# A change to a kernel

A Trainium2 kernel in raw Bass. Each change is traced through the code before it is run; then its result is given, and at the end why.

## The inputs

From the reference program:

~~~python
D_MODEL = 1024
BATCH = 1
SEQ = 512
DEPTH = 1
N_META = 16
CHUNK = 64
N_PAD = CHUNK - N_META
GLA_HEADS = 4
GLA_DK = 128
GLA_DV = 256
GLA_KEY = GLA_HEADS * GLA_DK
GLA_VAL = GLA_HEADS * GLA_DV
GATE_RANK = 16
GATE_TAU = 16.0
SSM_WIDTH = D_MODEL
SSM_GROUP = 16
SSM_GROUPS = SSM_WIDTH // SSM_GROUP
SSM_STATE = 64
D_FF = 4 * D_MODEL
EPS = 1e-6
Q_END = GLA_KEY
K_END = Q_END + GLA_KEY
V_END = K_END + GLA_VAL
R_END = V_END + GLA_VAL
A_END = R_END + GATE_RANK
U_END = A_END + SSM_WIDTH
G1_END = U_END + D_MODEL
IN_WIDTH = G1_END + D_MODEL
N_HEADS = 8
QK_NOPE_DIM = 64
QK_ROPE_DIM = 32
V_HEAD_DIM = 64
Q_LORA_RANK = 384
KV_LORA_RANK = 256
ROPE_BASE = 10000.0
Q_BLOCK = 128
QK_DIM = QK_NOPE_DIM + QK_ROPE_DIM
ATTN_WIDTH = N_HEADS * V_HEAD_DIM
CONV_CHANNELS = 512
CONV_KERNEL = 31
N_GROUPS = 4
EXPERTS_PER_GROUP = 8
TOP_K_IN_GROUP = 2
D_EXPERT = 128
IN_COLS = Q_LORA_RANK + KV_LORA_RANK + QK_ROPE_DIM + 2 * CONV_CHANNELS + 2 * D_MODEL
def setup_inputs(seed=0):
    out = dict(first_inputs(seed))
    for name, value in second_inputs(seed + 1).items():
        if name != "x":
            out[name + "_2"] = value
    return out
def setup_inputs(seed=0):
    import zlib
    import numpy as np
    out = dict(_drawn_inputs(seed))
    spreads = {}
    factors = {'a_re': 8.0,
     'b_re': 3.301,
     'b_im': 3.365,
     'c_re': 3.314,
     'c_im': 3.359,
     'b_glu': 4.515,
     'ada_b_2': 5.447,
     'norm1_g_2': 8.0,
     'norm2_g_2': 8.0,
     'q_norm_g_2': 8.0,
     'w_uq_2': 4.716,
     'kv_norm_g_2': 8.0,
     'conv_b_2': 8.0,
     'conv_ln_g_2': 8.0,
     'conv_ln_b_2': 8.0,
     'router_group_b_2': 8.0,
     'router_expert_b_2': 8.0,
     'final_norm_g_2': 2.754}
    for name, (base, spread) in spreads.items():
        noise = np.random.default_rng([zlib.crc32(name.encode()), seed]).standard_normal(out[name].shape)
        drawn = base * np.exp(spread * noise) if base else spread * noise
        out[name] = __import__('jax').numpy.asarray(drawn.astype(out[name].dtype))
    for name, factor in factors.items():
        out[name] = (out[name] * factor).astype(out[name].dtype)
    return out
~~~

## The kernel

This version passes the check below. Parts that the changes do not touch are left out, as marked.

~~~python
from contextlib import ExitStack
import math
import numpy as np
import concourse.bass as bass
from concourse import mybir
F32 = mybir.dt.float32
I32 = mybir.dt.int32
U32 = mybir.dt.uint32
F32R = mybir.dt.float32r
BF16 = mybir.dt.bfloat16
ALU = mybir.AluOpType
ACT = mybir.ActivationFunctionType
# ... lines 13 to 36 left out
PLAN = ([("k", i) for i in range(2)] + [("v", i) for i in range(4)] + [("q", i) for i in range(2)]
# ... lines 38 to 68 left out
UNIT = {p: n for n, p in enumerate(PLAN)}
# ... lines 70 to 79 left out
    def sig(self, *names):
        self.n += 1
        for name in names:
            self.table[name] = (self.sem, self.n)
        return self.sem, 1
    def own(self):
        return self.sem, self.n
    def end(self, *name):
        self.table[name] = (self.sem, self.n)
    def wait_ge(self, sem, value):
        if value > self.met.get(sem.name, 0):
            self.g.wait_ge(sem, value)
            self.met[sem.name] = value
class Banks:
    def __init__(self, banks):
        self.banks, self.place = banks, {}
# ... lines 96 to 100 left out
        before = self.tenant.get(i)
# ... lines 102 to 105 left out
    def close(self, *tile):
        self.open.discard(tile)
        i = self.place[tile]
        self.order.remove(i)
        self.order.append(i)
    def at(self, *tile):
        return self.banks[self.place[tile]][:, :]
def program(nc, W, wmoe, mcst, vecs, cst, xT, wal, wgu, bc, rw, posr, posc, xslot, yslot, prep, bbar, ushuf, yshuf, out):
    ctx = ExitStack()
    with ctx:
        MUL, ADD, SUB, MAX = ALU.mult, ALU.add, ALU.subtract, ALU.max
        def semaphore(name):
# ... lines 118 to 124 left out
        res_landed = [semaphore(f"res_landed{i}") for i in range(2)]
# ... lines 126 to 141 left out
        def at(*name):
            if not counted:
                return values.get(name, (pe_done, 0))
            return values[name]
# ... lines 146 to 149 left out
        banks = Banks([ctx.enter_context(nc.psum_tensor(f"bank{i}", [128, 512], F32)) for i in range(8)])
# ... lines 151 to 165 left out
        def vec(name):
            o, n = VOFF[name]
            return vt[:, o:o + n]
# ... lines 169 to 191 left out
        own = tile("own_group", 4744, 8)
# ... lines 193 to 206 left out
        mh, ml, gtmp = tile("m_high", 0, 8, 512, dt=F32R), tile("m_low", 29712, 8, 512, dt=F32R), tile("glu_tmp", 13312, 4, 512)
        X, nrm, Z = tile("x", 4096, 8, 512), tile("norm_tmp", 8192, 4, 512), tile("z", 10240, 8, 512)
# ... lines 209 to 211 left out
        hh, hl = tile("h_high", 0, 8, 512, dt=F32R), tile("h_low", 14336, 8, 512, dt=F32R)
        fh, fl, adab = tile("f_high", 18432, 16, 512, dt=F32R), tile("f_low", 26624, 16, 512, dt=F32R), tile("ada_sum", 34816, 2048)
        cact = small[:, 0:8]
        ada = [adat[:, 8 * k:8 * k + 8] for k in range(6)]
# ... lines 216 to 259 left out
        TK, TC = (slice(0, 256), slice(256, 512)), (slice(0, 2), slice(2, 4))
# ... lines 261 to 295 left out
        def tensor(g):
            p = Tally(g, pe_done, values)
            banks.begin()
            def fresh(*tile_):
                b, before = banks.take(*tile_)
                if before:
                    p.wait_ge(*at("free", *before))
                return b
            def mm(o, l, r, first, last_):
                return g.matmul(o, l, r, start=first, stop=last_, skip_group_check=True)
            def three(o, wh, wl, xh, xl, first, last_):
                mm(o, wh, xh, first, False)
                mm(o, wh, xl, False, False)
                return mm(o, wl, xh, False, last_)
            def weights(n, nk, size):
                return [wst[:, side(n), z, 0:size].rearrange("p (k m) -> p k m", k=nk) for z in range(2)]
            def linear(name, i, cuts, nk=8, size=2048, each=None, beside=None, after=None):
                n = UNIT[name, i]
                wh, wl = weights(n, nk, size)
                per = size // nk // 128
                p.wait_ge(*at("low", n))
                if each and i == 0:
                    grown = [(j, tag, xh, xl, fresh(name, j, tag)[:, 0:xh.shape[2]]) for j in range(per) for tag, xh, xl in cuts]
                    for k in range(nk):
                        p.wait_ge(*at(each, k))
                        for j, tag, xh, xl, b in grown:
                            m = slice(128 * j, 128 * j + 128)
                            t = three(b, wh[:, k, m], wl[:, k, m], xh[:, k, :], xl[:, k, :], k == 0, k == nk - 1)
                            if k == nk - 1:
                                t.then_inc(*p.sig((name, j, tag), ("used", n)))
                        if beside and k:
                            beside(k - 1)
                    for j, tag, *_ in grown:
                        banks.close(name, j, tag)
                    if beside:
                        beside(nk - 1)
                    return
                for j in range(per):
                    m = slice(128 * j, 128 * j + 128)
                    for tag, xh, xl in cuts:
                        b = fresh(name, per * i + j, tag)[:, 0:xh.shape[2]]
                        for k in range(nk):
                            t = three(b, wh[:, k, m], wl[:, k, m], xh[:, k, :], xl[:, k, :], k == 0, k == nk - 1)
                            if k == nk - 1:
                                t.then_inc(*p.sig((name, per * i + j, tag), ("used", n)))
                            if after:
                                after(nk * j + k)
                        banks.close(name, per * i + j, tag)
# ... lines 344 to 362 left out
            for half in range(2):
                for kg in range(2):
                    n = UNIT["v", 2 * half + kg]
                    wh, wl = weights(n, 4, 2048)
# ... lines 367 to 522 left out
            for i in range(4):
                linear("glua", i, [(0, gh, gl)])
                linear("glub", i, [(0, gh, gl)])
                if i in (1, 2):
                    linear("zs", i + 1, xr)
            p.end("end", "glu", "pe")
            def sum_by_token(name, x, k=7, first=0):
                b = fresh(name) if k == first else banks.at(name)
                p.wait_ge(*at(name, "square", k))
                for m in range(4):
                    t = mm(b[:, m:m + 1], x[:, 128 * m:128 * m + 128], ones[:, 0:1], k == first and m == 0, k == 7)
                t.then_inc(*p.sig((name,), (name, "summed", k)))
                if k == 7:
                    banks.close(name)
            def spread_scale(name):
                b = fresh(name, "scale")
                p.wait_ge(*at("inverse", name))
                for m in range(4):
                    t = mm(b[:, 128 * m:128 * m + 128], rt4[:, m:m + 1].to_broadcast([128, 128]), ident, True, True)
                t.then_inc(*p.sig((name, "scale")))
                banks.close(name, "scale")
            def sum_half(name, z, x, first=True, last=True):
                b = fresh(name, z) if first else banks.at(name, z)
                for m in range(2):
                    t = mm(b[:, m:m + 1], x[:, 128 * m:128 * m + 128], ones[:, 0:1], first and m == 0, last)
                t.then_inc(*p.sig((name, z)))
                if last:
                    banks.close(name, z)
            def spread_half(name, z):
                b = fresh(name, "scale", z)
                p.wait_ge(*at("inverse", name, z))
                for m in range(2):
                    t = mm(b[:, 128 * m:128 * m + 128], rt4[:, 2 * z + m:2 * z + m + 1].to_broadcast([128, 128]), ident, True, True)
                t.then_inc(*p.sig((name, "scale", z)))
                banks.close(name, "scale", z)
            def in_halves(name, xh, xl, rows, beside):
                for z in range(2):
                    for i in range(2):
                        n = UNIT[name, i]
                        wh, wl = weights(n, 8, 2048)
                        p.wait_ge(*at("low", n))
                        grown = [fresh(name, 2 * i + j, z)[:, 0:256] for j in range(2)]
                        for k in range(8):
                            p.wait_ge(*at(rows, k, z))
                            for j in range(2):
                                m = slice(128 * j, 128 * j + 128)
                                t = three(grown[j], wh[:, k, m], wl[:, k, m], xh[:, k, TK[z]], xl[:, k, TK[z]], k == 0, k == 7)
                                if k == 7:
                                    t.then_inc(*p.sig((name, 2 * i + j, z), ("used", n)))
# ... lines 572 to 582 stand in the diff
                    t = mm(b[:, j:j + 1], adab[:, 128 * j:128 * j + 128], ones[:, 0:1], True, True)
                    if j == 15:
# ... lines 585 to 596 stand in the diff
                            for m in range(4):
                                t = mm(b[:, m:m + 1], x2[:, 128 * m:128 * m + 128], ones[:, 0:1], m == 0, m == 3)
                            t.then_inc(*p.sig(("ffn_pre",)))
                            banks.close("ffn_pre")
                        if (hf, i) == (1, 7):
                            p.end("end", "f1", "pe")
                    else:
                        c, kg = (i - 8) // 2, (i - 8) % 2
                        n = UNIT["f2", 8 * hf + i - 8]
                        wh, wl = weights(n, 8, 2048)
                        p.wait_ge(*at("low", n))
                        p.wait_ge(*at("f_split", 16 * hf + 8 * kg + 7))
                        for j in range(2):
                            b = fresh("f2", hf, 2 * c + j) if kg == 0 else banks.at("f2", hf, 2 * c + j)
                            for k in range(8):
                                t = three(b, wh[:, k, 128 * j:128 * j + 128], wl[:, k, 128 * j:128 * j + 128],
                                          fh[:, 8 * kg + k, :], fl[:, 8 * kg + k, :], kg == 0 and k == 0, kg == 1 and k == 7)
                                if k == 7:
                                    t.then_inc(*p.sig(("f2", hf, 2 * c + j), ("used", n), ("f_read", hf)))
                                if column:
                                    column(8 * j + k)
                            if kg:
                                banks.close("f2", hf, 2 * c + j)
                    n = UNIT["f1", 8 * hf + i] if i < 8 else UNIT["f2", 8 * hf + i - 8]
                    column = None
                    if PLAN[n + 1][0] == "ada" and PLAN[n + 1][1] % 8 == 7:
                        p.wait_ge(*at("ada_sum", PLAN[n + 1][1]))
                        column = modulation(PLAN[n + 1][1] // 8)
            def row_sum(k, z):
                p.wait_ge(*at("attn_pre", "square", k, z))
                sum_half("attn_pre", z, mt[:, k, TK[z]], k == 0, k == 7)
            for z in range(2):
                for kg in range(2):
                    n = UNIT["f2", 14 + kg]
                    wh, wl = weights(n, 8, 2048)
                    p.wait_ge(*at("low", n))
                    if (z, kg) == (1, 0):
                        p.wait_ge(*at("ada_sum", 23))
                        column = modulation(2)
                    for j in range(2):
                        b = fresh("f2", 1, 6 + j, z) if kg == 0 else banks.at("f2", 1, 6 + j, z)
                        for k in range(8):
                            t = three(b[:, 0:256], wh[:, k, 128 * j:128 * j + 128], wl[:, k, 128 * j:128 * j + 128],
                                      fh[:, 8 * kg + k, TK[z]], fl[:, 8 * kg + k, TK[z]], kg == 0 and k == 0, kg == 1 and k == 7)
                            if k == 7:
                                t.then_inc(*p.sig(("f2", 1, 6 + j, z), ("used", n), ("f_read", 1)))
# ... lines 643 to 648 left out
                        if (z, kg, j) == (1, 0, 0):
                            p.wait_ge(*at("ffn_post", "square", 7, 0))
# ... lines 651 to 657 left out
            def second_half(z, i, k):
                if (z, i, k) == (0, 0, 3):
                    p.wait_ge(*at("ffn_post", "square", 7, 1))
# ... lines 661 to 694 left out
            wh, wl = weights(nkv, 2, 2048)
            p.wait_ge(*at("low", nkv))
# ... lines 697 to 714 left out
            for m in range(4):
# ... lines 716 to 719 left out
                t.then_inc(*p.sig(("v2", m), ("used", nkv)))
# ... lines 721 to 904 left out
        def scalar(g):
# ... lines 906 to 911 left out
            def next_high(name, i):
                k = ORDER[UNIT[name, i]] + 1
                if k < len(SPL):
                    high(SPL[k])
# ... lines 916 to 1052 left out
            def spread(cb):
# ... lines 1054 to 1058 left out
                for k in range(2):
                    for e in range(2):
                        r = slice(64 * e, 64 * e + 64)
                        x = BB[r, k, 64 * cb:64 * cb + 64].rearrange("p (q h) -> p q h", q=4)
                        g.activation(BZ2[r, :, 128 * k + e:128 * k + e + 121:8], x, ACT.Copy, scale=1.0 - 2 * k).then_inc(*a.sig(("b_spread", cb)))
            def moduli(cb):
                if cb > 1:
                    a.wait_ge(*at("scanned", cb - 2))
                g.activation(RHO[:, cb % 2, :, 1:65], rho8[:, 4 * cb:4 * cb + 4].unsqueeze(2).to_broadcast([128, 4, 64]), ACT.Copy).then_inc(
                    *a.sig(("moduli", cb)))
            def weights_turned(cb):
                for k in range(2):
                    a.wait_ge(*at("gt", cb, k))
                    g.activation(GT[:, cb % 2, k, :], banks.at("gt", cb, k), ACT.Copy).then_inc(*a.sig(("free", "gt", cb, k), ("g_turned", cb, k)))
            def toeplitz(cb):
# ... lines 1074 to 1077 left out
                for k in range(8):
                    g.activation(o[:, :, k], banks.at("kt", cb)[:, 0:128], ACT.Copy, scale=own[:, k:k + 1]).then_inc(
                        *a.sig(("free", "kt", cb), ("toeplitz", cb)))
            def across_out(cb):
# ... lines 1082 to 1084 left out
                for e in range(2):
                    a.wait_ge(*at("across", cb, e))
                    g.activation(YA[z][:, e::2, :], banks.at("across", cb, e)[:, 0:256].rearrange("p (q c) -> p q c", q=4), ACT.Copy).then_inc(
# ... lines 1088 to 1090 left out
            def gelu_square(cb):
                a.wait_ge(*at("y", cb))
                g.activation(YB[cb % 2], U[:, cb, :, 2:66], ACT.Square, scale=math.sqrt(0.044715)).then_inc(*a.sig(("gelu_square", cb)))
# ... lines 1094 to 1123 left out
            def mixed_high(lo):
                for k in range(lo, lo + 4):
                    g.activation(in_chunks(gh[:, k, :]), by_token(k), ACT.Copy).then_inc(*a.sig(("g_high", k)))
# ... lines 1127 to 1130 left out
            for i in range(1, 4):
# ... lines 1132 to 1136 left out
                if i == 2:
                    a.wait_ge(*at("end", "ssm", "dve"))
                    a.wait_ge(*at("r_gated", 7))
                    for k in range(8):
                        g.activation(oh[:, k, :], O[:, k, :], ACT.Copy).then_inc(*a.sig(("o_high", k)))
# ... lines 1142 to 1152 left out
            for i in range(4):
                next_high("glua", i)
                next_high("glub", i)
                for j in (2 * i, 2 * i + 1):
# ... lines 1157 to 1164 left out
                    g.activation(mh[:, j, :], SZ[:, j, :], ACT.Copy).then_inc(*a.sig(("m_high", j)))
                if i in (1, 2):
                    next_high("zs", i + 1)
                    for j in (2 * i + 2, 2 * i + 3):
                        a.wait_ge(*at("zs", j, 0))
                        a.wait_ge(*at("glua_out", j - 4))
                        g.activation(sgz[j % 4], banks.at("zs", j, 0), ACT.Sigmoid).then_inc(*a.sig(("free", "zs", j, 0), ("zs_out", j)))
            a.end("end", "glu", "act")
            def square(name, k, x):
                if k > 2:
                    a.wait_ge(*at(name, "summed", k - 3))
                g.activation(nrm[:, k % 3, :], x, ACT.Square).then_inc(*a.sig((name, "square", k)))
            def square_half(name, j, z, x):
                a.wait_ge(*at(name, "added", j - 2))
                g.activation(nrm[:, j % 2, TK[z]], x, ACT.Square).then_inc(*a.sig((name, "to_add", j, z)))
            def square_to_add(name, j, x):
                if j > 2:
                    a.wait_ge(*at(name, "added", j - 2))
                g.activation(nrm[:, 2, :] if j == 0 else nrm[:, j % 2, :], x, ACT.Square).then_inc(*a.sig((name, "to_add", j)))
            def root_table():
                g.activation(small[:, 40:41], eps, ACT.Sqrt).then_inc(*a.sig())
            def root_half(name, z):
                a.wait_ge(*at(name, z))
                g.activation(rt4[:, TC[z]], banks.at(name, z)[:, 0:2], ACT.Sqrt, scale=1.0 / 1024, bias=eps).then_inc(*a.sig(("free", name, z), ("root", name, z)))
            def root_by_token(name):
                a.wait_ge(*at(name))
                g.activation(rt4, banks.at(name)[:, 0:4], ACT.Sqrt, scale=1.0 / 1024, bias=eps).then_inc(*a.sig(("free", name), ("root", name)))
# ... lines 1192 to 1216 stand in the diff
                        if hf:
                            a.wait_ge(*at("f_read", 0))
                        g.activation(fh[:, j % 16, :], nrm[:, 2 * z, :], ACT.Square).then_inc(*a.sig(("f_high", j)))
                for i in range(8 - hf):
                    next_high("f2", 8 * hf + i)
                    if i % 2 == 0:
                        continue
                    for j in (i - 1, i):
                        if hf == 0:
                            if j == 0:
                                a.wait_ge(*at("ffn_pre", "x_summed", 7))
                            a.wait_ge(*at("f2", 0, j))
                            g.activation(Z[:, j, :], banks.at("f2", 0, j), ACT.Copy).then_inc(*a.sig(("free", "f2", 0, j), ("f2_half", j)))
                        else:
                            a.wait_ge(*at("f2_out", j))
                            square_to_add("ffn_post", j, Z[:, j, :])
                    if hf and i == 5:
                        root_table()
            def last_square(j, z):
                a.wait_ge(*at("f2_out", j, z))
                square_half("ffn_post", j, z, Z[:, j, TK[z]])
# ... lines 1238 to 1240 left out
            def x_squares(z):
                for k in range(8):
                    a.wait_ge(*at("attn_pre", "x", k, z))
                    a.wait_ge(*at("end", "f1", "pe"))
                    g.activation(mt[:, k, TK[z]], X[:, k, TK[z]], ACT.Square).then_inc(*a.sig(("attn_pre", "square", k, z)))
            def h_high(k, z):
                a.wait_ge(*at("h2_value", k, z))
                g.activation(hh2[:, k, TK[z]], mt[:, k, TK[z]], ACT.Identity, bias=ada[0][:, k:k + 1]).then_inc(*a.sig(("h2_high", k, z)))
            def conv_rows(i, z):
                for j in (2 * i, 2 * i + 1):
                    a.wait_ge(*at("cin", j, z))
                    g.activation(CA[:, j, TK[z]], banks.at("cin", j, z)[:, 0:256], ACT.Copy).then_inc(*a.sig(("free", "cin", j, z), ("cin_out", j)))
# ... lines 1253 to 1258 left out
            root_half("attn_pre", 0)
# ... lines 1260 to 1289 left out
            for i in range(3):
                next_high("lat", i)
                for j in (2 * i, 2 * i + 1):
                    if j < 5:
                        a.wait_ge(*at("lat", j, 0))
                        g.activation(LAT[:, j, :], banks.at("lat", j, 0), ACT.Copy).then_inc(*a.sig(("free", "lat", j, 0), ("lat_out", j)))
            sqs = [acc[:, 0, :], acc[:, 1, :], nrm[:, 0, :], nrm[:, 1, :], nrm[:, 2, :]]
            for k in range(5):
                a.wait_ge(*at("lat_out", k))
                g.activation(sqs[k], LAT[:, k, :], ACT.Square).then_inc(*a.sig(("lat_square", k)))
# ... lines 1300 to 1305 left out
            for name, lo, n, h in (("q_ms", 0, 3, qlh), ("kv_ms", 3, 2, kvh)):
# ... lines 1307 to 1311 left out
                for k in range(n):
                    a.wait_ge(*at("lat_value", lo + k))
                    g.activation(h[:, k, :], LAT[:, lo + k, :], ACT.Copy).then_inc(*a.sig(("lat_high", lo + k)))
# ... lines 1315 to 1321 left out
            for i in range(2):
                next_high("uq", i)
                for h in range(4 * i, 4 * i + 4):
                    j, e = 4 * i + 2 + (h % 4) // 2, h % 2
                    a.wait_ge(*at("uq", j, 0))
                    g.activation(QH[0:64, h, :], banks.at("uq", j, 0)[64 * e:64 * e + 64, :], ACT.Copy).then_inc(
                        *a.sig(("free", "uq", j, 0), ("nope_ready",)))
            next_high("kv", 0)
            for h in range(8):
                a.wait_ge(*at("kh", h // 2))
                g.activation(KH[0:64, h, :], banks.at("kh", h // 2)[64 * (h % 2):64 * (h % 2) + 64, :], ACT.Copy).then_inc(
# ... lines 1333 to 1339 left out
            def probs_out(h):
                for kb in range(4):
# ... lines 1342 to 1344 left out
                    g.activation(PT[4 * (h % 2) + kb], banks.at("pt", h, kb), ACT.Copy).then_inc(*a.sig(("free", "pt", h, kb), ("probs_t", h)))
# ... lines 1346 to 1487 left out
        def low(t, g, n):
            t.wait_ge(*at("high", n))
            hi = wst[:, side(n), 0, :].bitcast(F32)
            g.tensor_tensor(wst[:, side(n), 1, :], ringt[:, n % RING, :], hi, SUB).then_inc(*t.sig(("low", n), ("released", n)))
        def vector(g):
            v = Tally(g, dve_done, values)
            def next_low(name, i):
                k = ORDER[UNIT[name, i]] + 1
                if k < len(SPL) and SPL[k] not in POOL_LOW:
                    low(v, g, SPL[k])
# ... lines 1498 to 1785 left out
            def scan(cb):
# ... lines 1787 to 1794 left out
                g.tensor_tensor(t[2], s[0], e[:, 1], MUL).then_inc(*v.sig(("free", "sx", cb, 0)))
                v.wait_ge(*at("sx", cb, 1))
                g.tensor_tensor(t[1], s[1], e[:, 1], MUL).then_inc(*v.sig())
                g.tensor_tensor(t[3], s[1], e[:, 0], MUL).then_inc(*v.sig(("free", "sx", cb, 1)))
                v.wait_ge(*v.own())
                g.tensor_tensor(Zs[:, 0, :], tr[:, 0, :], tr[:, 1, :], ADD).then_inc(*v.sig())
                g.tensor_tensor(Zs[:, 1, :], tr[:, 2, :], tr[:, 3, :], SUB).then_inc(*v.sig())
# ... lines 1802 to 1819 left out
                g.tensor_tensor(SX[:, z, 1, :], flat[:, 256:512], flat[:, 768:1024], SUB).then_inc(*v.sig(("states", cb)))
# ... lines 1821 to 1864 left out
            for k in range(8):
                v.wait_ge(*at("o_high", k))
                g.tensor_tensor(ol[:, k, :], O[:, k, :], oh[:, k, :].bitcast(F32), SUB).then_inc(*v.sig(("o_split", k)))
            for k in range(8):
                v.wait_ge(*at("g_high", k))
                v.wait_ge(*v.own())
                g.tensor_tensor(in_chunks(gl[:, k, :]), by_token(k), in_chunks(gh[:, k, :].bitcast(F32)), SUB).then_inc(*v.sig(("g_split", k)))
            next_low("zs", 1)
            for i in range(4):
                next_low("og", i)
# ... lines 1875 to 1879 left out
            for i in range(4):
                next_low("glua", i)
# ... lines 1882 to 1886 left out
                next_low("glub", i)
                for j in (2 * i, 2 * i + 1):
# ... lines 1889 to 1895 left out
                    g.tensor_tensor(ml[:, j, :], SZ[:, j, :], mh[:, j, :].bitcast(F32), SUB).then_inc(*v.sig(("m_split", j)))
                if i in (1, 2):
                    next_low("zs", i + 1)
            v.end("end", "glu", "dve")
            def sums(name, j):
                if j:
                    v.wait_ge(*at(name, "to_add", j))
                    g.tensor_tensor(nrm[:, 2, :], nrm[:, 2, :], nrm[:, j % 2, :], ADD).then_inc(*v.sig((name, "added", j), (name, "square", j)))
                    v.wait_ge(*v.own())
            def sums_half(name, j, z):
                if j:
                    v.wait_ge(*at(name, "to_add", j, z))
                    g.tensor_tensor(nrm[:, 2, TK[z]], nrm[:, 2, TK[z]], nrm[:, j % 2, TK[z]], ADD).then_inc(
                        *v.sig((name, "added", j, z), (name, "added", j), (name, "square", 7, z)))
                    v.wait_ge(*v.own())
            def inverse_half(name, z, times=None):
                v.wait_ge(*at("root", name, z))
                g.reciprocal(rt4[:, TC[z]], rt4[:, TC[z]]).then_inc(*v.sig(*([] if times is not None else [("inverse", name, z)])))
                if times is not None:
                    v.wait_ge(*v.own())
                    g.tensor_tensor(rt4[:, TC[z]], rt4[:, TC[z]], times[:, TC[z]], MUL).then_inc(*v.sig(("inverse", name, z)))
            def residual_half(name, after, z, gain, then=None, beside=None):
                scale = banks.at(after, "scale", z)[:, 0:256]
                v.wait_ge(*at(after, "scale", z))
                for k in range(10):
                    if k < 8:
                        if name == "ffn_pre" and z == 0 and k % 4 == 0:
                            v.wait_ge(res_landed[k // 4], 16)
                        if name == "ffn_pre":
                            v.wait_ge(*at("wo_out", k) if k < 4 else at("wo_out", k, z))
                        v.wait_ge(*v.own())
                        g.scalar_tensor_tensor(out=Z[:, k, TK[z]], in0=Z[:, k, TK[z]], scalar=gain[:, k:k + 1], in1=scale, op0=MUL, op1=MUL).then_inc(
                            *v.sig((name, "z", k, z), ("free", after, "scale", z)))
                        if k % 2 == 0:
                            v.wait_ge(*v.own())
                            g.tensor_tensor(X[:, k, TK[z]], X[:, k, TK[z]], Z[:, k, TK[z]], ADD).then_inc(*v.sig((name, "x", k, z)))
                    if then and k > 1:
                        then(k - 2)
                    if beside:
                        beside(k)
            def inverse_by_token(name, times=None):
                v.wait_ge(*at("root", name))
                g.reciprocal(rt4, rt4).then_inc(*v.sig(*([] if times is not None else [("inverse", name)])))
# ... lines 1939 to 1975 stand in the diff
            def ada_begin(n):
                q, k = PLAN[n][1] // 8, PLAN[n][1] % 8
                u = ringt[:, n % RING, :]
                v.wait_ge(*landed(n))
                if k == 0:
                    if q:
                        v.wait_ge(*at("ada", q - 1))
                    g.tensor_scalar(adab, u, cact[:, 0:1], None, MUL).then_inc(*v.sig(("released", n)))
                else:
                    v.wait_ge(*at("ada_sum", PLAN[n][1] - 1))
                    g.scalar_tensor_tensor(out=adab, in0=u, scalar=cact[:, k:k + 1], in1=adab, op0=MUL, op1=ADD).then_inc(*v.sig(("released", n)))
                v.end("ada_sum", PLAN[n][1])
            def ada_end(n):
                q = PLAN[n][1] // 8
# ... lines 1990 to 2002 stand in the diff
                        break
                    if hf or i:
                        next_low(*PLAN[n])
                    if i < 8:
                        for j in (2 * (8 * hf + i), 2 * (8 * hf + i) + 1):
                            r, s = nrm[:, 2 * (j % 2), :], nrm[:, 2 * (j % 2) + 1, :]
                            v.wait_ge(*at("f1", j, 0))
                            g.tensor_scalar(r, banks.at("f1", j, 0), 0.0, None, MAX).then_inc(
                                *v.sig(("free", "f1", j, 0), ("relu", j)))
# ... lines 2012 to 2014 left out
                            v.wait_ge(*at("f_high", j))
                            g.tensor_tensor(fl[:, j % 16, :], s, fh[:, j % 16, :].bitcast(F32), SUB).then_inc(*v.sig(("f_split", j)))
                        if (hf, i) == (1, 1):
                            v.wait_ge(*at("ffn_pre"))
                            g.tensor_scalar(rx, banks.at("ffn_pre")[:, 0:4], 1.0 / 1024, eps, MUL, ADD).then_inc(*v.sig(("free", "ffn_pre")))
                            v.wait_ge(*v.own())
                            g.reciprocal(rx, rx).then_inc(*v.sig())
                    elif i % 2 and hf and i < 15:
                        for j in (i - 9, i - 8):
                            v.wait_ge(*at("f2", 1, j))
                            v.wait_ge(*at("f2_half", j))
                            g.tensor_tensor(Z[:, j, :], Z[:, j, :], banks.at("f2", 1, j), ADD).then_inc(*v.sig(("free", "f2", 1, j), ("f2_out", j)))
                            sums("ffn_post", j)
                    if summed:
                        ada_end(summed)
                        if beside:
                            ada_begin(n + 1)
                    summed = n + 1 if beside and PLAN[n + 1][1] % 8 == 7 else None
            def last_row(j, z):
                v.wait_ge(*at("f2", 1, j, z))
                v.wait_ge(*at("f2_half", j))
                g.tensor_tensor(Z[:, j, TK[z]], Z[:, j, TK[z]], banks.at("f2", 1, j, z)[:, 0:256], ADD).then_inc(
# ... lines 2037 to 2042 left out
            def h_value(k, z):
                v.wait_ge(*at("attn_pre", "x", k, z))
                g.scalar_tensor_tensor(out=mt[:, k, TK[z]], in0=X[:, k, TK[z]], scalar=g1[:, k:k + 1], in1=banks.at("attn_pre", "scale", z)[:, 0:256],
                                       op0=MUL, op1=MUL).then_inc(*v.sig(("h2_value", k, z), ("free", "attn_pre", "scale", z)))
            def h_split(k, z):
                v.wait_ge(*at("h2_high", k, z))
                g.scalar_tensor_tensor(out=hl2[:, k, TK[z]], in0=mt[:, k, TK[z]], scalar=ada[0][:, k:k + 1], in1=hh2[:, k, TK[z]].bitcast(F32),
                                       op0=ADD, op1=SUB).then_inc(*v.sig(("h2_split", k, z), ("h2_split", k)))
# ... lines 2051 to 2070 left out
            for gs, name, sc in ((g1, "norm1_g_2", ada[1]), (g2, "norm2_g_2", ada[4])):
                g.tensor_scalar(gs, sc, 1.0, None, ADD).then_inc(*v.sig())
                v.wait_ge(*v.own())
                g.tensor_tensor(gs, gs, vec(name), MUL).then_inc(*v.sig())
# ... lines 2075 to 2077 left out
            def between(k):
                if k == 1:
                    sums_half("ffn_post", 7, 1)
                if k == 4:
                    z_squares(1)
                if k == 6:
                    inverse_half("ffn_post", 1, rx)
# ... lines 2085 to 2092 left out
            def convolve(c):
# ... lines 2094 to 2098 left out
                for k in range(31):
                    i = CU[:, c, k:k + 512]
                    if k == 0:
                        v.wait_ge(*v.own())
                        g.tensor_scalar(grown, i, cw[:, c, 0:1], vec("conv_b_2")[:, c:c + 1], MUL, ADD).then_inc(*v.sig())
# ... lines 2104 to 2123 left out
            g.tensor_scalar(PR, PR, PI_IN, -PI_IN, ALU.min, MAX).then_inc(*v.sig(("angles",)))
# ... lines 2125 to 2363 left out
                    g.tensor_tensor(XL[z][:, k, :], b, XH[z][:, k, :].bitcast(F32), SUB).then_inc(*v.sig(("free", "xt", n, hf), ("xt_split", n, hf)))
            def turn_hidden(n, pr):
                z = pr % 2
                v.wait_ge(*at("th_high", n, pr))
                g.tensor_tensor(TL[:, z, :], banks.at("th", n, pr)[:, 0:256], TH[:, z, :].bitcast(F32), SUB).then_inc(
# ... lines 2369 to 2377 left out
                g.tensor_tensor(d[:, 0], d[:, 0], gu[:, :, 1, :], MUL).then_inc(*v.sig(("free", "gu", n, pr)))
                v.wait_ge(*v.own())
                g.tensor_tensor(d[:, 0], d[:, 0], c, MUL).then_inc(*v.sig(("hidden", n, pr)))
            def add_back(m):
                v.wait_ge(*at("xtk_out", 3))
                v.wait_ge(back_landed[m], 16)
                g.tensor_tensor(HT[:, m, 0:1024], HT[:, m, 0:1024], XTK[:, m, :], ADD).then_inc(*v.sig(("residual", m)))
# ... lines 2385 to 2433 left out
            for m in range(4):
                v.wait_ge(*at("residual", m))
# ... lines 2436 to 2442 left out
        def gpsimd(g):
            q = Tally(g, pool_done, values)
            def next_low(name, i):
                k = ORDER[UNIT[name, i]] + 1
                if k < len(SPL) and SPL[k] in POOL_LOW:
                    q.wait_ge(*q.own())
                    low(q, g, SPL[k])
# ... lines 2450 to 2458 left out
            for k in (1, 3, 5, 7):
                q.wait_ge(*at("xn_high", k))
                q.wait_ge(*q.own())
                g.tensor_tensor(xnl[:, k, :], HT0[:, k, :], xnh[:, k, :].bitcast(F32), SUB).then_inc(*q.sig(("xn", k)))
# ... lines 2463 to 2490 left out
            q.wait_ge(*q.own())
            g.memset(RHO[:, :, :, 0:1], 0.0).then_inc(*q.sig())
            g.memset(BZ2, 0.0).then_inc(*q.sig(("spread_zero",)))
            gate_r(1)
            gate_r(2)
            next_low("r", 3)
            gate_r(3)
# ... lines 2498 to 2516 stand in the diff
                if k:
                    q.wait_ge(*q.own())
                    g.tensor_tensor(x2, x2, Z[:, k % 2, :], ADD).then_inc(*q.sig(("ffn_pre", "x_summed", k)))
            residual_half("attn_pre", 0)
            residual_half("attn_pre", 1)
            q.wait_ge(*at("h2_split", 7))
            q.wait_ge(*q.own())
            g.memset(CU[:, :, 0:30], 0.0).then_inc(*q.sig(("conv_zero",)))
            for name, n in (("cin", 4), ("lat", 3), ("ga", 4), ("gc", 4)):
                for i in range(n):
                    next_low(name, i)
            q.wait_ge(*at("end", "gates", "pe"))
            next_low("uq", 0)
# ... lines 2530 to 2532 left out
            next_low("uq", 1)
            for c in range(4):
                q.wait_ge(*at("conv_sig", c))
                q.wait_ge(*q.own())
                g.tensor_tensor(CO[:, c, :], CO[:, c, :], nrm[:, c % 3, :], MUL).then_inc(*q.sig(("conv_silu", c)))
            def gather(c):
# ... lines 2539 to 2542 left out
                elif c < RING:
                    q.wait_ge(*at("low", max(n for n in SPL if n % RING == c)))
# ... lines 2545 to 2565 left out
        def sync(g):
# ... lines 2567 to 2626 left out
            for i in range(2):
                g.dma_start(X[:, 4 * i:4 * i + 4, :], xT[:, 4 * i:4 * i + 4, 16:NT]).then_inc(res_landed[i], 16)
# ... lines 2629 to 2693 left out
    own = p[:, None] % 8 == np.arange(8)[None, :]
    return np.concatenate([c[n] for n, _ in CST] + [own], axis=1).astype(np.float32), m.astype(np.float32)
def layout(a):
# ... lines 2697 to 2747 left out
    three = lambda w: w.reshape(-1, 128, w.shape[1]).transpose(1, 0, 2)
# ... lines 2749 to 2768 left out
~~~

## The check

Each version is built for the chip and then run in the instruction-level simulator with its race detector on. The run must end, and the outputs must be finite and agree with the reference within bounds. A version can fail by a data race, a semaphore race, a deadlock, NaN or inf, wrong values, a read of memory that it has not written, or a refusal by the build. The simulator fills memory that was never written with NaN and refuses most reads of bytes that still belong to an earlier tile.

## Change 1, to the kernel above

~~~diff
--- before.py
+++ after.py
@@ -572,11 +572,25 @@
                             beside(z, i, k)
                         for j in range(2):
                             banks.close(name, 2 * i + j, z)
-            for i in range(4):
+            for i in range(2):
                 linear("wo", i, [(0, mh, ml)], each="m_split")
+            for z in range(2):
+                for i in range(2, 4):
+                    n = UNIT["wo", i]
+                    wh, wl = weights(n, 8, 2048)
+                    p.wait_ge(*at("low", n))
+                    for j in range(2):
+                        b = fresh("wo", 2 * i + j, z)[:, 0:256]
+                        for k in range(8):
+                            t = three(b, wh[:, k, 128 * j:128 * j + 128], wl[:, k, 128 * j:128 * j + 128], mh[:, k, TK[z]], ml[:, k, TK[z]], k == 0, k == 7)
+                        t.then_inc(*p.sig(("wo", 2 * i + j, z), ("used", n)))
+                        banks.close("wo", 2 * i + j, z)
+                        if (z, i, j) == (1, 2, 0):
+                            p.wait_ge(*at("mix_post", "square", 7, 0))
+                            sum_half("mix_post", 0, nrm[:, 2, TK[0]])
+                        if (z, i, j) == (1, 2, 1):
+                            spread_half("mix_post", 0)
             p.end("end", "wo", "pe")
-            sum_by_token("mix_post", nrm[:, 2, :], first=7)
-            spread_scale("mix_post")
             def modulation(q):
                 b = fresh("ada", q)
                 def column(j):
@@ -585,12 +599,19 @@
                         t.then_inc(*p.sig(("ada", q)))
                         banks.close("ada", q)
                 return column
+            def wo_second(z, i, k):
+                if (z, i, k) == (0, 0, 3):
+                    p.wait_ge(*at("mix_post", "square", 7, 1))
+                    sum_half("mix_post", 1, nrm[:, 2, TK[1]])
+                if (z, i, k) == (0, 0, 6):
+                    spread_half("mix_post", 1)
             column = None
+            in_halves("f1", hh, hl, "h_split", wo_second)
             for hf in range(2):
-                for i in range(16 - 2 * hf):
+                for i in range(2 - 2 * hf, 16 - 2 * hf):
                     if i < 8:
                         n = 8 * hf + i
-                        linear("f1", n, [(0, hh, hl)], each="h_split", after=column)
+                        linear("f1", n, [(0, hh, hl)], after=column)
                         if (hf, i) == (1, 0):
                             b = fresh("ffn_pre")
                             p.wait_ge(*at("ffn_pre", "x_summed", 7))
@@ -1192,25 +1213,51 @@
             a.wait_ge(*at("end", "glu", "pe"))
             a.wait_ge(*at("end", "glu", "dve"))
             g.activation(cact, vec("c_2"), ACT.Sigmoid).then_inc(*a.sig(("c_sig",)))
-            for i in range(4):
+            for i in range(2):
                 next_high("wo", i)
-                if i == 3:
-                    root_table()
                 for j in (2 * i, 2 * i + 1):
                     b = banks.at("wo", j, 0)
                     a.wait_ge(*at("wo", j, 0))
                     square_to_add("mix_post", j, b)
                     g.activation(Z[:, j, :], b, ACT.Copy).then_inc(*a.sig(("free", "wo", j, 0), ("wo_out", j)))
-            root_by_token("mix_post")
-            next_high("f1", 0)
+            next_high("wo", 2)
+            root_table()
+            def wo_rows(j, z):
+                b = banks.at("wo", j, z)[:, 0:256]
+                a.wait_ge(*at("wo", j, z))
+                square_half("mix_post", j, z, b)
+                g.activation(Z[:, j, TK[z]], b, ACT.Copy).then_inc(*a.sig(("free", "wo", j, z), ("wo_out", j, z)))
+            def x_high(k, z):
+                a.wait_ge(*at("ffn_pre", "x", k, z))
+                g.activation(hh[:, k, TK[z]], X[:, k, TK[z]], ACT.Identity, scale=vec("g_ffn_pre")[:, k:k + 1]).then_inc(*a.sig(("h_high", k, z)))
+            for j in range(4, 8):
+                wo_rows(j, 0)
+            root_half("mix_post", 0)
+            wo_rows(4, 1)
+            wo_rows(5, 1)
+            next_high("wo", 3)
             a.wait_ge(*at("end", "wo", "pe"))
+            wo_rows(6, 1)
             for k in range(8):
-                a.wait_ge(*at("ffn_pre", "x", k))
-                g.activation(hh[:, k, :], X[:, k, :], ACT.Identity, scale=vec("g_ffn_pre")[:, k:k + 1]).then_inc(*a.sig(("h_high", k)))
+                x_high(k, 0)
+                if k == 3:
+                    wo_rows(7, 1)
+                if k == 5:
+                    next_high("f1", 0)
+            root_half("mix_post", 1)
+            for k in range(8):
+                x_high(k, 1)
+            def f_rows(j, z):
+                a.wait_ge(*at("relu", j, z))
+                g.activation(fh[:, j, TK[z]], nrm[:, 2 * (j % 2), TK[z]], ACT.Square).then_inc(*a.sig(("f_high", j, z)))
+            for z in range(2):
+                for j in range(4):
+                    f_rows(j, z)
+                    if (z, j) == (1, 1):
+                        next_high("f1", 1)
             for hf in range(2):
-                for i in range(8):
-                    if hf or i:
-                        next_high("f1", 8 * hf + i)
+                for i in range(2 - 2 * hf, 8):
+                    next_high("f1", 8 * hf + i)
                     for j in (2 * (8 * hf + i), 2 * (8 * hf + i) + 1):
                         z = j % 2
                         a.wait_ge(*at("relu", j))
@@ -1939,37 +1986,31 @@
                 if times is not None:
                     v.wait_ge(*v.own())
                     g.tensor_tensor(rt4, rt4, times, MUL).then_inc(*v.sig(("inverse", name)))
-            def residual(name, after, gain, then=None, times=None):
-                inverse_by_token(after, times)
-                scale = banks.at(after, "scale")
-                v.wait_ge(*at(after, "scale"))
-                for k in range(10):
-                    if k == 0:
-                        v.wait_ge(res_landed[0], 16)
-                        v.wait_ge(*v.own())
-                    elif k == 4:
-                        v.wait_ge(res_landed[1], 16)
-                    if k < 8:
-                        if name == "ffn_pre":
-                            v.wait_ge(*at("wo_out", k))
-                        g.scalar_tensor_tensor(out=Z[:, k, :], in0=Z[:, k, :], scalar=gain[:, k:k + 1], in1=scale, op0=MUL, op1=MUL).then_inc(
-                            *v.sig((name, "z", k), ("free", after, "scale")))
-                        if k % 2 == 0:
-                            v.wait_ge(*v.own())
-                            g.tensor_tensor(X[:, k, :], X[:, k, :], Z[:, k, :], ADD).then_inc(*v.sig((name, "x", k)))
-                    if then and k > 1:
-                        then(k - 2)
-            def split_h(k):
-                if k == 0:
-                    v.wait_ge(*at("end", "wo", "pe"))
-                v.wait_ge(*at("h_high", k))
-                g.scalar_tensor_tensor(out=hl[:, k, :], in0=X[:, k, :], scalar=vec("g_ffn_pre")[:, k:k + 1], in1=hh[:, k, :].bitcast(F32),
-                                       op0=MUL, op1=SUB).then_inc(*v.sig(("h_split", k)))
-            for i in range(4):
+            def split_x(k, z):
+                v.wait_ge(*at("h_high", k, z))
+                g.scalar_tensor_tensor(out=hl[:, k, TK[z]], in0=X[:, k, TK[z]], scalar=vec("g_ffn_pre")[:, k:k + 1], in1=hh[:, k, TK[z]].bitcast(F32),
+                                       op0=MUL, op1=SUB).then_inc(*v.sig(("h_split", k, z)))
+            for i in range(2):
                 next_low("wo", i)
                 for j in (2 * i, 2 * i + 1):
                     sums("mix_post", j)
-            residual("ffn_pre", "mix_post", vec("g_mix_post"), split_h)
+            next_low("wo", 2)
+            for j in range(4, 8):
+                sums_half("mix_post", j, 0)
+            inverse_half("mix_post", 0)
+            sums_half("mix_post", 4, 1)
+            def between(k):
+                if k == 1:
+                    sums_half("mix_post", 5, 1)
+                if k == 5:
+                    next_low("wo", 3)
+                if k == 6:
+                    sums_half("mix_post", 6, 1)
+            residual_half("ffn_pre", "mix_post", 0, vec("g_mix_post"), lambda k: split_x(k, 0), between)
+            sums_half("mix_post", 7, 1)
+            next_low("f1", 0)
+            inverse_half("mix_post", 1)
+            residual_half("ffn_pre", "mix_post", 1, vec("g_mix_post"), lambda k: split_x(k, 1))
             v.wait_ge(*at("c_sig"))
             g.tensor_tensor(cact, cact, vec("c_2"), MUL).then_inc(*v.sig())
             v.wait_ge(*v.own())
@@ -1990,13 +2031,28 @@
                 v.wait_ge(*at("ada", q))
                 g.tensor_tensor(adat[:, 16 * q:16 * q + 16], banks.at("ada", q)[:, 0:16], vec("ada_b_2")[:, 16 * q:16 * q + 16], ADD).then_inc(
                     *v.sig(("free", "ada", q), ("modulation", q)))
+            def f_rows(j, z):
+                r, s = nrm[:, 2 * (j % 2), TK[z]], nrm[:, 2 * (j % 2) + 1, TK[z]]
+                v.wait_ge(*at("f1", j, z))
+                g.tensor_scalar(r, banks.at("f1", j, z)[:, 0:256], 0.0, None, MAX).then_inc(
+                    *v.sig(("free", "f1", j, z), ("relu", j, z)))
+                v.wait_ge(*v.own())
+                g.tensor_tensor(s, r, r, MUL).then_inc(*v.sig())
+                v.wait_ge(*v.own())
+                v.wait_ge(*at("f_high", j, z))
+                g.tensor_tensor(fl[:, j, TK[z]], s, fh[:, j, TK[z]].bitcast(F32), SUB).then_inc(*v.sig(("f_split", j)))
+            ada_begin(UNIT["ada", 0])
+            ada_begin(UNIT["ada", 1])
+            for z in range(2):
+                for j in range(4):
+                    f_rows(j, z)
+                    if (z, j) == (1, 1):
+                        next_low("f1", 1)
             summed = None
             for hf in range(2):
-                for i in range(16):
+                for i in range(2 - 2 * hf, 16):
                     n = UNIT["f1", 8 * hf + i] if i < 8 else UNIT["f2", 8 * hf + i - 8]
                     beside = PLAN[n + 1][0] == "ada"
-                    if (hf, i) == (0, 0):
-                        next_low(*PLAN[n])
                     if beside and not summed:
                         ada_begin(n + 1)
                     if (hf, i) == (1, 15):
@@ -2498,19 +2554,15 @@
             for i in range(4):
                 next_low("zg", i)
             next_low("zs", 0)
-            def residual(name):
-                for k in (1, 3, 5, 7):
-                    q.wait_ge(*at(name, "z", k))
-                    q.wait_ge(*q.own())
-                    g.tensor_tensor(X[:, k, :], X[:, k, :], Z[:, k, :], ADD).then_inc(*q.sig((name, "x", k)))
             def residual_half(name, z):
                 for k in (1, 3, 5, 7):
                     q.wait_ge(*at(name, "z", k, z))
                     q.wait_ge(*q.own())
                     g.tensor_tensor(X[:, k, TK[z]], X[:, k, TK[z]], Z[:, k, TK[z]], ADD).then_inc(*q.sig((name, "x", k, z)))
-            residual("ffn_pre")
+            residual_half("ffn_pre", 0)
+            residual_half("ffn_pre", 1)
             q.wait_ge(*at("f_split", 3))
-            q.wait_ge(*at("ffn_pre", "x", 6))
+            q.wait_ge(*at("ffn_pre", "x", 6, 1))
             for k in range(8):
                 q.wait_ge(*q.own())
                 g.tensor_tensor(x2 if k == 0 else Z[:, k % 2, :], X[:, k, :], X[:, k, :], MUL).then_inc(*q.sig())
~~~

### Trace

1. Hunks in order.
- PE: `wo` units 0, 1 stay whole through `linear`. Units 2, 3 run per half z on 256 columns into banks ("wo", 4..7, z). `sum_half`/`spread_half("mix_post", 0)` go inside, and the whole-row sum and spread are removed.
- PE: `wo_second` does half 1 of `mix_post` beside `in_halves("f1", ...)`, and the f1 loop starts at i = 2 for hf = 0.
- ACT: `wo_rows`, `x_high`, two `root_half` and `f_rows` replace the whole-row forms. Buffers: nrm, Z, hh, fh, rt4.
- DVE: `residual` and `split_h` become halves, with `sums_half`, `inverse_half`, `between` and `split_x`.
- DVE: `f_rows` and two early `ada_begin`; the loop start moves.
- Pool: the whole `residual` goes; two `residual_half("ffn_pre", z)` stand in for it, and the x wait is renamed.

2. How a name becomes a number. `sig` increments `self.n` and sets `self.table[name] = (self.sem, self.n)`, so a name signalled twice keeps the later count. `at` returns `values[name]` once `counted`, and each Tally shown gets `values`. The driver of the two passes is left out. Names such as `("toeplitz", cb)`, signalled eight times in a loop, and `("used", n)` take the last of their increments. When ACT emits its counted waits, a DVE name therefore stands for its last DVE increment, whichever of the two engines is emitted first.

3. PE, new `wo` part. For z = 0: i = 2 gives rows 4, 5 and i = 3 gives rows 6, 7. Then z = 1 gives 4, 5, 6, 7. The matmuls read `mh[:, k, TK[z]]` and `ml`. Are those ready? `each="m_split"` in unit 0 has PE wait for all eight k, on the same queue before. Output `[:, 0:256]` at 1 KiB lies within one bank, and k == 0 starts each group. The first mid-loop wait is `at("mix_post", "square", 7, 0)` at (1, 2, 0). By then PE has issued all of z = 0 and row 4 of z = 1, so the ACT inputs for z = 0 do not depend on that wait.

4. ACT, first rows. j = 0 writes `nrm[:, 2, :]`, j = 1 writes `nrm[:, 1, :]`, j = 2 writes `nrm[:, 0, :]`; neither j = 1 nor j = 2 passes `if j > 2`. j = 3 waits ("added", 1), signalled only once, by whole-row `sums`. DVE runs `sums` for j = 1, 2, 3, matching these. This part proceeds.

5. ACT, half rows. `for j in range(4, 8): wo_rows(j, 0)` calls `square_half`, whose first line is `a.wait_ge(*at(name, "added", j - 2))`, with no z.
- j = 4: waits ("added", 2), from whole-row `sums`. Met.
- j = 5: waits ("added", 3), likewise. Met.
- j = 6: waits ("added", 4).
- j = 7: waits ("added", 5).

Who signals ("mix_post", "added", 4)? `sums_half` does, through `(name, "added", j, z), (name, "added", j)`. It is called with j = 4 twice: in the z = 0 loop and again as `sums_half("mix_post", 4, 1)`. By step 2 the kept count is that of the second call.

6. Does the second call come before ACT needs it? DVE order is:
- `for j in range(4, 8): sums_half("mix_post", j, 0)`
- `inverse_half("mix_post", 0)`
- `sums_half("mix_post", 4, 1)`

In the loop, j = 4 and j = 5 pass: their ("to_add", 4, 0) and ("to_add", 5, 0) have been signalled. At j = 6 DVE waits ("mix_post", "to_add", 6, 0), which is signalled only by ACT's `square_half` for (6, 0). That ACT instruction stands behind the wait for ("added", 4), which is met only by `sums_half("mix_post", 4, 1)`, later in DVE's program. ACT waits for a DVE instruction behind DVE's own wait for ACT.

With numbers: let d be the DVE count after `sums_half(4, 0)`. Then (5, 0), (6, 0), (7, 0) give d+1, d+2, d+3. `inverse_half` adds one, d+4, and (4, 1) is d+5. ACT asks for at least d+5 while DVE stands at d+1.

7. Could something break the cycle? `Tally.wait_ge` skips only when the value is already met by an earlier wait of the same engine. ACT's earlier DVE waits in this stretch are for ("added", 2) and ("added", 3), below d. The next, `root_half`, comes after. Could the table hold the earlier (4, 0) count instead? Only if ACT were emitted between the two DVE calls, and each engine's program is one function body. The former user of `square_half`, `last_square`, takes rows through ("f2_out", j, z) for the last f2 unit, rows 6 and 7. It waits on ("added", 4) and ("added", 5), which whole-row `sums("ffn_post", j)` signals once each. That call never met two signals; the new one does. The PSUM page in the Trainium skill calls the ScalarE and VectorE queues strict FIFO, so neither engine can pass its blocked instruction. The cycle stands.

8. Row 7 repeats the fault: ("added", 5) takes the count of `sums_half("mix_post", 5, 1)` in `between(1)`, later still.

9. The rest, supposing that wait were passed. `x_high(k, 0)` stands behind `a.wait_ge(*at("end", "wo", "pe"))` and `wo_rows(6, 1)`. `split_x(0, 0)` runs at k = 2, after `between(1)` has done (5, 1). Row (6, 1) needs ("added", 4) from (4, 1), before the residual, so no second cycle shows there. `x_high` overwriting the hh bytes shared with mh follows that end wait.

10. `f_rows` on DVE writes `nrm[:, 2, TK[0]]` at j = 1. PE's `sum_half("mix_post", 1, ...)` reads half 1 of that row. Issued at (0, 0, 3), it precedes on PE's queue the f1 signals that `f_rows` waits for, so the read is ordered. The two early `ada_begin` calls depend on PLAN positions, which are left out. Pool's odd rows signal ("ffn_pre", "x", k, z) for both z, and `residual_half` on DVE signals the even ones, so every x name has a writer.

11. Res: `residual_half` has `if name == "ffn_pre" and z == 0 and k % 4 == 0` with `v.wait_ge(res_landed[k // 4], 16)`. At k = 0 and 4 both X loads are awaited before their first use; k = 8 is outside `k < 8`. Closed.

12. Weighing. The cycle of steps 5 to 7 is on every schedule, because both queues are in order and the count is fixed. It halts ACT at row 6, half 0, and DVE at the same row, before any output. PE then stops for lack of ("square", 7, 0). No race or value fault is needed to reach it. The forecast is a deadlock.

Verdict before the run: it deadlocks (chance of passing: 4 in 100).

### Result

The version deadlocked.

~~~text
DeadlockException: Deadlock detected!
simulate(): machine quiescent with 8 timeline(s) still parked — deadlock:
  Core 0: DVE waits for ACT, ACT waits for DVE.
  Core 0: DVE is stuck at I-11417 (TensorTensor, kernel.py:1955): act_done (Sem101) is 389 and must be >= 390. ACT I-9172 (Activation, kernel.py:1200) would add 1, but ACT is stuck at it; 541 more instructions would add to it.
  Core 0: ACT is stuck at I-9172 (Activation, kernel.py:1200): dve_done (Sem102) is 626 and must be >= 630. DVE I-11417 (TensorTensor, kernel.py:1955) would add 1, but DVE is stuck at it; 962 more instructions would add to it.
  Core 0: PE is stuck at I-3417 (EventSemaphore, just before kernel.py:305): dve_done (Sem102) is 626 and must be >= 628. DVE I-11417 (TensorTensor, kernel.py:1955) would add 1, but DVE is stuck at it; 962 more instructions would add to it.
  Core 0: PL is stuck at I-13451 (EventSemaphore, just before kernel.py:2561): dve_done (Sem102) is 626 and must be >= 633. DVE I-11417 (TensorTensor, kernel.py:1955) would add 1, but DVE is stuck at it; 962 more instructions would add to it.
  Core 0: SP is stuck at I-14116 (DMACopy, kernel.py:2623): dve_done (Sem102) is 626 and must be >= 645. DVE I-11417 (TensorTensor, kernel.py:1955) would add 1, but DVE is stuck at it; 962 more instructions would add to it.
~~~

## Trying a fix

Steps 5 and 6 found this fault. ACT, at 1200, wants dve_done 630, the count of `sums_half("mix_post", 4, 1)`; DVE, at 1955 with 626, wants act_done 390 from that square. `square_half` has to name its own half, and whole-row `sums` has to supply both half names.

~~~diff
--- before.py
+++ after.py
@@ -1197,5 +1197,5 @@
                 g.activation(nrm[:, k % 3, :], x, ACT.Square).then_inc(*a.sig((name, "square", k)))
             def square_half(name, j, z, x):
-                a.wait_ge(*at(name, "added", j - 2))
+                a.wait_ge(*at(name, "added", j - 2, z))
                 g.activation(nrm[:, j % 2, TK[z]], x, ACT.Square).then_inc(*a.sig((name, "to_add", j, z)))
             def square_to_add(name, j, x):
@@ -1948,5 +1948,6 @@
                 if j:
                     v.wait_ge(*at(name, "to_add", j))
-                    g.tensor_tensor(nrm[:, 2, :], nrm[:, 2, :], nrm[:, j % 2, :], ADD).then_inc(*v.sig((name, "added", j), (name, "square", j)))
+                    g.tensor_tensor(nrm[:, 2, :], nrm[:, 2, :], nrm[:, j % 2, :], ADD).then_inc(
+                        *v.sig((name, "added", j), (name, "added", j, 0), (name, "added", j, 1), (name, "square", j)))
                     v.wait_ge(*v.own())
             def sums_half(name, j, z):
~~~

Row 6 of half 0 then waits for `sums_half(4, 0)` at count 625, already reached, and row 7 for 626. Each square still follows the last read of its own columns. Rows 4 and 5, and the last rows of `ffn_post`, find their names in whole-row `sums`. No increment is added. The main risk is a hidden second wait: the X loads on SP may stand behind a weight load, in left-out lines, that needs count 645, after the residual has begun. Chance of passing: 82 in 100.

The patched version passed the check.

The run confirms the patch in the simulator (the patched version was not run on a chip). It cures the fault and gives up no overlap. The forecast's doubt about the X loads was a guess at left-out SP lines, and the pass rules it out for this check. `sums_half` still signals the ambiguous `(name, "added", j)`; no printed line still waits on that name for a half row, so it could be dropped if no left-out line does.

## Why change 1 failed

The deciding rule comes from the code: `sig` overwrites `self.table[name]`, so a name keeps its last count. Before the change the printed caller of `square_half`, `last_square`, was safe, because ("added", 4) and ("added", 5) of `ffn_post` are signalled once each, by whole-row `sums`. By the Trainium skill's PSUM page the ScalarE and VectorE queues are strict FIFO, so a chip would hang too.

The trace in hindsight. The trace's forecast was right. Steps 5 to 7 decided it: the later signal of ("added", 4), DVE at d+1, ACT asking d+5. With d = 625 these are 626 and 630, as printed. Step 12's halt of PE on ("square", 7, 0) is d+3 = 628, also as printed. One clause of step 7 is wrong: it counts `root_half` as ACT's next DVE wait, but `root_half` waits on `at(name, z)`, which PE's `sum_half` signals; the cycle does not rest on it. Step 3 is wrong to call `at("mix_post", "square", 7, 0)` the first mid-loop wait: `p.wait_ge(*at("low", n))` and the waits in `fresh` stand earlier in the same loop. PE had passed them when it stopped at 628.

Step 8's second fault, ("added", 5) kept from `between(1)`, is absent from the patched version, where row 7 waits on ("added", 5, z).

Step 2 rested on left-out lines for the driver of the two passes; the printed 630 agrees with its reading. Step 10 left the two early `ada_begin` calls open. The failing run stopped before them; the patched version keeps both calls and passed, so they block nothing in this check.

To carry over. When whole-row work is split into halves and a signal name without the half is signalled once per half, check which call's count the table keeps, and whether the signalling engine, before it reaches that call, must wait for something that stands behind the waiter in the waiter's own in-order program.
